# Output projection moved to split fp32r products with streamed loads, and the split norm's squares run one token group ahead

A Trainium2 kernel in raw Bass, reviewed for correctness before it was run.

## The reference

~~~python
import jax, jax.numpy as jnp
from jax import lax
import numpy as np
D_MODEL = 1024
BATCH = 1
SEQ = 1024
DEPTH = 2
GRID_W = 64
CTX_LEN = 256
MIX_W = D_MODEL
N_MIXERS = 4
GROUP_W = MIX_W // N_MIXERS
HEAD_DIM = 64
N_HEADS = GROUP_W // HEAD_DIM
GLA_DK = HEAD_DIM // 2
GLA_QK_W = N_HEADS * GLA_DK
GLA_RANK = 16
GLA_NORMALIZER = 16.0
GLA_CHUNK = 64
MLSTM_CHUNK = 64
CONV_K = 3
SGU_CHUNK = 128
D_FF = 256 * ((8 * D_MODEL // 3 + 255) // 256)
N_EXPERTS = 8
TOP_K = 2
D_FF_EXPERT = 7 * D_MODEL // 2
N_DENSE = (DEPTH + 1) // 2
N_MOE = DEPTH // 2
EPS = 1e-6
IN_SPLITS = (GLA_QK_W, GLA_QK_W, GROUP_W, GROUP_W, 2 * GLA_RANK,
             GROUP_W, GROUP_W, GROUP_W, GROUP_W, 4 * N_HEADS,
             GROUP_W, GROUP_W,
             GROUP_W)
REC_W = 2 * GLA_QK_W + 2 * GROUP_W + 2 * GLA_RANK + 4 * GROUP_W + 4 * N_HEADS
D_IN = REC_W + 3 * GROUP_W
F32 = jnp.float32
kernel_name = 'hybrid_parallel_mixer_dit_block'
def rmsnorm(x, g):
    x32 = x.astype(F32)
    y = x32 * lax.rsqrt(jnp.mean(x32 * x32, axis=-1, keepdims=True) + EPS)
    return (y * g.astype(F32)).astype(x.dtype)
def modulate(xn, shift, scale):
    return xn * (1 + scale) + shift
def heads(x, dh):
    b, t, _ = x.shape
    return x.reshape(b, t, -1, dh).transpose(0, 2, 1, 3)
def merge_heads(x):
    b, h, t, d = x.shape
    return x.transpose(0, 2, 1, 3).reshape(b, t, h * d)
def flip_t(x):
    return jnp.flip(x, axis=2)
def split_cols(p):
    parts, o = [], 0
    for s in IN_SPLITS:
        if o >= p.shape[-1]:
            break
        parts.append(p[..., o:o + s])
        o += s
    return parts
def conv2d_grid(x, w, rows, cols):
    b, t, ch = x.shape
    y = lax.conv_general_dilated(x.reshape(b, rows, cols, ch), w[:, :, None, :].astype(x.dtype),
                                 window_strides=(1, 1), padding='SAME',
                                 dimension_numbers=('NHWC', 'HWIO', 'NHWC'), feature_group_count=ch)
    return y.reshape(b, t, ch)
def gla_scan(q, k, v, log_a, s0, with_output):
    b, h, t, dk = q.shape
    dv = v.shape[-1]
    n = t // GLA_CHUNK
    q, k, log_a = (a.reshape(b, h, n, GLA_CHUNK, dk) for a in (q, k, log_a))
    v = v.reshape(b, h, n, GLA_CHUNK, dv)
    cum = jnp.cumsum(log_a, axis=3)
    cum_last = cum[:, :, :, -1:, :]
    upd = jnp.einsum('bhnld,bhnlv->bhndv', k * jnp.exp(cum_last - cum), v)
    decay = jnp.exp(cum_last[:, :, :, 0, :])
    def step(s, inp):
        d, u = inp
        return d[..., None] * s + u, s
    s_fin, s_prev = lax.scan(step, s0, (jnp.moveaxis(decay, 2, 0), jnp.moveaxis(upd, 2, 0)))
    if not with_output:
        return None, s_fin
    s_prev = jnp.moveaxis(s_prev, 0, 2)
    q_dec = q * jnp.exp(cum)
    mask = jnp.tril(jnp.ones((GLA_CHUNK, GLA_CHUNK), dtype=bool))
    scores = jnp.where(mask, jnp.einsum('bhnld,bhnsd->bhnls', q_dec, k * jnp.exp(-cum)), 0.0)
    o = jnp.einsum('bhnls,bhnsv->bhnlv', scores, v) + jnp.einsum('bhnld,bhndv->bhnlv', q_dec, s_prev)
    return o.reshape(b, h, t, dv), s_fin
def mlstm_scan(q, k, v, ig, lf, state, with_output):
    b, h, t, dk = q.shape
    dv = v.shape[-1]
    n = t // MLSTM_CHUNK
    L = MLSTM_CHUNK
    q, k = (a.reshape(b, h, n, L, dk) for a in (q, k))
    v = v.reshape(b, h, n, L, dv)
    ig, lf = (a.reshape(b, h, n, L) for a in (ig, lf))
    cum = jnp.cumsum(lf, axis=3)
    cum_last = cum[..., -1]
    w_end = cum_last[..., None] - cum + ig
    m_chunk = jnp.max(w_end, axis=-1)
    w_k = jnp.exp(w_end - m_chunk[..., None])
    upd_c = jnp.einsum('bhnl,bhnld,bhnlv->bhndv', w_k, k, v)
    upd_n = jnp.einsum('bhnl,bhnld->bhnd', w_k, k)
    def step(carry, inp):
        c_st, n_st, m_st = carry
        fl, mc, uc, un = inp
        m_new = jnp.maximum(fl + m_st, mc)
        a = jnp.exp(fl + m_st - m_new)
        g = jnp.exp(mc - m_new)
        c_new = a[..., None, None] * c_st + g[..., None, None] * uc
        n_new = a[..., None] * n_st + g[..., None] * un
        return (c_new, n_new, m_new), (c_st, n_st, m_st)
    xs = tuple(jnp.moveaxis(a, 2, 0) for a in (cum_last, m_chunk, upd_c, upd_n))
    fin, prev = lax.scan(step, state, xs)
    if not with_output:
        return None, fin
    c_prev, n_prev, m_prev = (jnp.moveaxis(a, 0, 2) for a in prev)
    mask = jnp.tril(jnp.ones((L, L), dtype=bool))
    d_log = jnp.where(mask, cum[..., :, None] - cum[..., None, :] + ig[..., None, :], -jnp.inf)
    inter_log = cum + m_prev[..., None]
    m_row = jnp.maximum(inter_log, jnp.max(d_log, axis=-1))
    s = jnp.exp(d_log - m_row[..., None]) * jnp.einsum('bhnld,bhnsd->bhnls', q, k)
    w_int = jnp.exp(inter_log - m_row)
    num = jnp.einsum('bhnls,bhnsv->bhnlv', s, v) + w_int[..., None] * jnp.einsum('bhnld,bhndv->bhnlv', q, c_prev)
    den = jnp.sum(s, axis=-1) + w_int * jnp.einsum('bhnld,bhnd->bhnl', q, n_prev)
    out = num / jnp.maximum(jnp.abs(den), jnp.exp(-m_row))[..., None]
    return out.reshape(b, h, t, dv), fin
def gla_inputs(parts, w_lr, b_lr):
    b, t, _ = parts[0].shape
    q = heads(parts[0], GLA_DK) * GLA_DK ** -0.5
    k = heads(parts[1], GLA_DK)
    v = heads(parts[2], HEAD_DIM)
    lr = parts[4].reshape(b, t, 2, GLA_RANK)
    la = jax.nn.log_sigmoid(jnp.einsum('btjr,jrd->jbtd', lr, w_lr) + b_lr[:, None, None, :]) / GLA_NORMALIZER
    return q, k, v, heads(la[0], GLA_DK), heads(la[1], GLA_DK)
def gla_output(o, g, norm_g):
    o = o * lax.rsqrt(jnp.mean(o * o, axis=-1, keepdims=True) + EPS)
    return merge_heads(o) * norm_g * jax.nn.silu(g)
def gla_mixer(parts, parts_c, w_lr, b_lr, norm_g, ctx_out):
    q, k, v, la_f, la_b = gla_inputs(parts, w_lr, b_lr)
    qc, kc, vc, lac_f, lac_b = gla_inputs(parts_c, w_lr, b_lr)
    s0 = jnp.zeros(qc.shape[:2] + (GLA_DK, HEAD_DIM), F32)
    oc_f, s_f = gla_scan(qc, kc, vc, lac_f, s0, ctx_out)
    oc_b, s_b = gla_scan(flip_t(qc), flip_t(kc), flip_t(vc), flip_t(lac_b), s0, ctx_out)
    o_f, _ = gla_scan(q, k, v, la_f, s_f, True)
    o_b, _ = gla_scan(flip_t(q), flip_t(k), flip_t(v), flip_t(la_b), s_b, True)
    out = gla_output(o_f + flip_t(o_b), parts[3], norm_g)
    out_c = gla_output(oc_f + flip_t(oc_b), parts_c[3], norm_g) if ctx_out else None
    return out, out_c
def mlstm_inputs(parts, conv_w, gate_b, rows, cols):
    b, t, _ = parts[5].shape
    qk = jax.nn.silu(conv2d_grid(jnp.concatenate([parts[5], parts[6]], axis=-1), conv_w, rows, cols))
    q = heads(qk[..., :GROUP_W], HEAD_DIM)
    k = heads(qk[..., GROUP_W:], HEAD_DIM) * HEAD_DIM ** -0.5
    v = heads(parts[7], HEAD_DIM)
    gates = (parts[9].reshape(b, t, 2, 2, N_HEADS) + gate_b).transpose(2, 3, 0, 4, 1)
    return (q, k, v, gates[0, 0], jax.nn.log_sigmoid(gates[0, 1]),
            gates[1, 0], jax.nn.log_sigmoid(gates[1, 1]))
def mlstm_mixer(parts, parts_c, conv_w, gate_b, rows, ctx_out):
    q, k, v, i_f, f_f, i_b, f_b = mlstm_inputs(parts, conv_w, gate_b, rows, GRID_W)
    qc, kc, vc, ic_f, fc_f, ic_b, fc_b = mlstm_inputs(parts_c, conv_w, gate_b, 1, parts_c[5].shape[1])
    nb, nh = qc.shape[:2]
    st0 = (jnp.zeros((nb, nh, HEAD_DIM, HEAD_DIM), F32), jnp.zeros((nb, nh, HEAD_DIM), F32),
           jnp.zeros((nb, nh), F32))
    hc_f, st_f = mlstm_scan(qc, kc, vc, ic_f, fc_f, st0, ctx_out)
    hc_b, st_b = mlstm_scan(flip_t(qc), flip_t(kc), flip_t(vc), flip_t(ic_b), flip_t(fc_b), st0, ctx_out)
    h_f, _ = mlstm_scan(q, k, v, i_f, f_f, st_f, True)
    h_b, _ = mlstm_scan(flip_t(q), flip_t(k), flip_t(v), flip_t(i_b), flip_t(f_b), st_b, True)
    out = jax.nn.sigmoid(parts[8]) * merge_heads(h_f + flip_t(h_b))
    out_c = jax.nn.sigmoid(parts_c[8]) * merge_heads(hc_f + flip_t(hc_b)) if ctx_out else None
    return out, out_c
def sgu(u, v, w_s, b_s):
    b, t, _ = v.shape
    mu = jnp.mean(v, axis=-1, keepdims=True)
    vn = (v - mu) * lax.rsqrt(jnp.mean((v - mu) ** 2, axis=-1, keepdims=True) + EPS)
    vg = vn.reshape(b, t // SGU_CHUNK, SGU_CHUNK, N_HEADS, HEAD_DIM)
    mixed = jnp.einsum('gls,bnsgc->bnlgc', w_s, vg) + b_s.T[:, :, None]
    return u * mixed.reshape(b, t, GROUP_W)
def fourier_mix(u):
    b, t, _ = u.shape
    ug = u.astype(F32).reshape(b, t, N_HEADS, HEAD_DIM)
    return jnp.fft.fft2(ug, axes=(1, 3), norm='ortho').real.reshape(b, t, GROUP_W)
def token_mixers(h, hc, w_in, gla_w_lr, gla_b_lr, gla_norm_g, mlstm_conv, mlstm_gate_b, sgu_w, sgu_b, ctx_out):
    rows = h.shape[1] // GRID_W
    parts = split_cols((h @ w_in).astype(F32))
    parts_c = split_cols((hc @ (w_in if ctx_out else w_in[:, :REC_W])).astype(F32))
    gla, gla_c = gla_mixer(parts, parts_c, gla_w_lr, gla_b_lr, gla_norm_g, ctx_out)
    ml, ml_c = mlstm_mixer(parts, parts_c, mlstm_conv, mlstm_gate_b, rows, ctx_out)
    sg = sgu(parts[10], parts[11], sgu_w, sgu_b)
    fo = fourier_mix(parts[12])
    mix = jnp.concatenate([gla, ml, sg, fo], axis=-1).astype(h.dtype)
    if not ctx_out:
        return mix, None
    sg_c = sgu(parts_c[10], parts_c[11], sgu_w, sgu_b)
    fo_c = fourier_mix(parts_c[12])
    mix_c = jnp.concatenate([gla_c, ml_c, sg_c, fo_c], axis=-1).astype(hc.dtype)
    return mix, mix_c
def swiglu(h, w_g, w_u, w_d):
    return (jax.nn.silu(h @ w_g) * (h @ w_u)) @ w_d
def moe_ffn(h, w_router, w_g, w_u, w_d):
    b, t, d = h.shape
    hf = h.reshape(-1, d)
    logits = (hf @ w_router).astype(F32)
    top_v, top_i = lax.top_k(logits, TOP_K)
    gates = jax.nn.softmax(top_v, axis=-1)
    flat_e = top_i.reshape(-1)
    order = jnp.argsort(flat_e)
    tok = order // TOP_K
    xs = hf[tok]
    sizes = jnp.bincount(flat_e, length=N_EXPERTS).astype(jnp.int32)
    g = lax.ragged_dot(xs, w_g, sizes)
    u = lax.ragged_dot(xs, w_u, sizes)
    y = lax.ragged_dot(jax.nn.silu(g) * u, w_d, sizes)
    y = y * gates.reshape(-1)[order][:, None].astype(y.dtype)
    return jnp.zeros_like(hf).at[tok].add(y).reshape(b, t, d)
def setup_inputs(seed: int = 0) -> dict:
    key = jax.random.key(seed)
    ks = jax.random.split(key, 25)
    nrm = jax.random.normal
    s = D_MODEL ** -0.5
    fbias = jnp.zeros((DEPTH, 2, 2, N_HEADS), F32).at[:, :, 1, :].set(jnp.linspace(3.0, 6.0, N_HEADS))
    return {
        'x': nrm(ks[0], (BATCH, SEQ, D_MODEL), F32),
        'c': nrm(ks[1], (BATCH, D_MODEL), F32),
        'ctx': nrm(ks[2], (BATCH, CTX_LEN, D_MODEL), F32),
        'c_ctx': nrm(ks[3], (D_MODEL,), F32),
        'w_ada': nrm(ks[4], (DEPTH, D_MODEL, 6 * D_MODEL), F32) * s,
        'b_ada': 0.02 * nrm(ks[5], (DEPTH, 6 * D_MODEL), F32),
        'norm_mix_g': 1.0 + 0.1 * nrm(ks[6], (DEPTH, D_MODEL), F32),
        'norm_ffn_g': 1.0 + 0.1 * nrm(ks[7], (DEPTH, D_MODEL), F32),
        'w_in': nrm(ks[8], (DEPTH, D_MODEL, D_IN), F32) * s,
        'w_out': nrm(ks[9], (DEPTH, MIX_W, D_MODEL), F32) * MIX_W ** -0.5,
        'gla_w_lr': nrm(ks[10], (DEPTH, 2, GLA_RANK, GLA_QK_W), F32) * GLA_RANK ** -0.5,
        'gla_b_lr': 0.1 * nrm(ks[11], (DEPTH, 2, GLA_QK_W), F32),
        'gla_norm_g': 1.0 + 0.1 * nrm(ks[12], (DEPTH, GROUP_W), F32),
        'mlstm_conv': nrm(ks[13], (DEPTH, CONV_K, CONV_K, 2 * GROUP_W), F32) / CONV_K,
        'mlstm_gate_b': fbias + 0.1 * nrm(ks[14], (DEPTH, 2, 2, N_HEADS), F32),
        'sgu_w': nrm(ks[15], (DEPTH, N_HEADS, SGU_CHUNK, SGU_CHUNK), F32) * SGU_CHUNK ** -0.5,
        'sgu_b': 1.0 + 0.1 * nrm(ks[16], (DEPTH, N_HEADS, SGU_CHUNK), F32),
        'ffn_w_gate': nrm(ks[17], (N_DENSE, D_MODEL, D_FF), F32) * s,
        'ffn_w_up': nrm(ks[18], (N_DENSE, D_MODEL, D_FF), F32) * s,
        'ffn_w_down': nrm(ks[19], (N_DENSE, D_FF, D_MODEL), F32) * D_FF ** -0.5,
        'moe_router': nrm(ks[20], (N_MOE, D_MODEL, N_EXPERTS), F32) * s,
        'moe_w_gate': nrm(ks[21], (N_MOE, N_EXPERTS, D_MODEL, D_FF_EXPERT), F32) * s,
        'moe_w_up': nrm(ks[22], (N_MOE, N_EXPERTS, D_MODEL, D_FF_EXPERT), F32) * s,
        'moe_w_down': nrm(ks[23], (N_MOE, N_EXPERTS, D_FF_EXPERT, D_MODEL), F32) * D_FF_EXPERT ** -0.5,
        'final_norm_g': 1.0 + 0.1 * nrm(ks[24], (D_MODEL,), F32),
    }
def reference(x, c, ctx, c_ctx, w_ada, b_ada, norm_mix_g, norm_ffn_g, w_in, w_out, gla_w_lr, gla_b_lr,
              gla_norm_g, mlstm_conv, mlstm_gate_b, sgu_w, sgu_b, ffn_w_gate, ffn_w_up, ffn_w_down,
              moe_router, moe_w_gate, moe_w_up, moe_w_down, final_norm_g):
    xc = ctx
    for l in range(DEPTH):
        ctx_out = l < DEPTH - 1
        mod = jnp.split(jax.nn.silu(c) @ w_ada[l] + b_ada[l], 6, axis=-1)
        mod_c = jnp.split(jax.nn.silu(c_ctx) @ w_ada[l] + b_ada[l], 6, axis=-1)
        sh1, sc1, g1, sh2, sc2, g2 = (m[:, None, :] for m in mod)
        csh1, csc1, cg1, csh2, csc2, cg2 = mod_c
        h = modulate(rmsnorm(x, norm_mix_g[l]), sh1, sc1)
        hc = modulate(rmsnorm(xc, norm_mix_g[l]), csh1, csc1)
        mix, mix_c = token_mixers(h, hc, w_in[l], gla_w_lr[l], gla_b_lr[l], gla_norm_g[l], mlstm_conv[l],
                                  mlstm_gate_b[l], sgu_w[l], sgu_b[l], ctx_out)
        x = x + g1 * (mix @ w_out[l])
        if ctx_out:
            xc = xc + cg1 * (mix_c @ w_out[l])
        h = modulate(rmsnorm(x, norm_ffn_g[l]), sh2, sc2)
        i = l // 2
        if l % 2 == 0:
            x = x + g2 * swiglu(h, ffn_w_gate[i], ffn_w_up[i], ffn_w_down[i])
            if ctx_out:
                hc = modulate(rmsnorm(xc, norm_ffn_g[l]), csh2, csc2)
                xc = xc + cg2 * swiglu(hc, ffn_w_gate[i], ffn_w_up[i], ffn_w_down[i])
        else:
            x = x + g2 * moe_ffn(h, moe_router[i], moe_w_gate[i], moe_w_up[i], moe_w_down[i])
            if ctx_out:
                hc = modulate(rmsnorm(xc, norm_ffn_g[l]), csh2, csc2)
                xc = xc + cg2 * moe_ffn(hc, moe_router[i], moe_w_gate[i], moe_w_up[i], moe_w_down[i])
    return rmsnorm(x, final_norm_g)
_drawn_inputs = setup_inputs
def setup_inputs(seed=0):
    import zlib
    import numpy as np
    out = dict(_drawn_inputs(seed))
    spreads = {}
    factors = {}
    for name, (base, spread) in spreads.items():
        noise = np.random.default_rng([zlib.crc32(name.encode()), seed]).standard_normal(out[name].shape)
        drawn = base * np.exp(spread * noise) if base else spread * noise
        out[name] = __import__('jax').numpy.asarray(drawn.astype(out[name].dtype))
    for name, factor in factors.items():
        out[name] = (out[name] * factor).astype(out[name].dtype)
    return out
~~~

## The kernel before

This version passed the check below.

Parts that the change does not touch are left out, as marked.

~~~python
from contextlib import ExitStack
import concourse.bass as bass
import numpy as np
from concourse import mybir
F32 = mybir.dt.float32
F32R = mybir.dt.float32r
I32 = mybir.dt.int32
U32 = mybir.dt.uint32
ACT = mybir.ActivationFunctionType
ALU = mybir.AluOpType
AX = mybir.AxisListType
P = 128
D = 1024
KD = D // P
CTX, SEQ = 256, 1024
T = CTX + SEQ
NT = T // P
NCT = CTX // P
GRID_W = 64
ROWS = SEQ // GRID_W
GROUPS = [(0, CTX), (CTX, 512), (CTX + 512, 512)]
NH, HD = 4, 64
GW = NH * HD
DFF = 2816
DFE = 3584
NE = 8
EPS = 1e-6
BIG = 1e30
UNIT = 2 * P
NUNIT = (2 * SEQ + NE * (UNIT - 1)) // UNIT
CST = {}
# ... lines 32 to 39 left out
NCST = _layout()
def constants():
# ... lines 42 to 48 left out
    put("negF", np.tile(np.where(s > l, BIG, 0.0), (1, 4)))
    put("negB", np.tile(np.where(s < l, BIG, 0.0), (1, 4)))
# ... lines 51 to 64 left out
    put("pref", np.tile(np.arange(NE, 0, -1.0), (P, 1)))
    put("koff", np.tile(UNIT * np.arange(NE * 1.0), (P, 1)))
    put("blk", np.tile(np.arange(NUNIT * 1.0), (P, 1)))
    put("half", np.tile(UNIT * np.arange(NUNIT * 1.0) + P, (P, 1)))
# ... lines 69 to 84 left out
class Phase:
# ... lines 86 to 90 left out
    def sb(self, name, shape, dt=F32):
        return self.stack.enter_context(self.nc.sbuf_tensor(f"{self.name}_{name}", shape, dt))
    def sem(self, name):
        s = self.stack.enter_context(self.nc.semaphore(f"{self.name}_{name}"))
# ... lines 95 to 287 left out
def phase_project(nc, io, S, l, hT, FM, TM, ctx_out):
# ... lines 289 to 306 left out
    NB = 8
    with Phase(nc, f"proj{l}") as ph:
# ... lines 309 to 320 left out
        with nc.Block() as block:
# ... lines 322 to 340 left out
            def _(pe):
                seen = -1
                for u, (i, kind, j, dst, a, n) in enumerate(units):
# ... lines 344 to 349 left out
                    for k in range(KD):
# ... lines 351 to 353 left out
                        else:
                            mm = nc.tensor.matmul(ps[:, u % NB, :], hT[:, k, a * P:(a + 1) * P], wring[:, i % 2, k, :],
                                                  start=(k == 0), stop=(k == KD - 1))
                    mm.then_inc(mm_done, 1)
            def evacuate(eng, copy, par):
                for u, (i, kind, j, dst, a, n) in enumerate(units):
                    if u % 2 != par:
                        continue
                    eng.wait_ge(mm_done, u + 1)
                    out = FM[:, dst, a:a + n] if kind == "fm" else TM[:, a, dst:dst + 512]
                    src = ps[:, u % NB, :n] if kind == "fm" else ps[:, u % NB, :]
                    copy(out, src).then_inc(ev[par], 1)
                eng.wait_ge(ev[par], (len(units) + 1 - par) // 2)
            @block.scalar
            def _(act):
# ... lines 369 to 372 left out
def phase_fourier(nc, io, S, l, FM, ctx_out):
    tiles = list(range(0 if ctx_out else NCT, NT))
    with Phase(nc, f"four{l}") as ph:
        Y = ph.sb("y", [P, NT, 512])
        dring = ph.sb("dft", [P, 3, 2, SEQ])
        dctx = ph.sb("dftc", [P, NCT, 2, CTX])
        Z = ph.sb("z", [P, 2, T])
# ... lines 380 to 383 left out
        with nc.Block() as block:
            @block.sync
            def _(sp):
# ... lines 387 to 393 left out
                a = 0 if ctx_out else CTX
                sp.dma_start(S["mixT_d"][:, 6:8, a:], Z[:, :, a:]).then_inc(st, 16)
                sp.wait_ge(st, 16)
            @block.tensor
            def _(pe):
                for i, n in enumerate(tiles):
# ... lines 400 to 404 left out
                    mm.then_inc(ymm, 1)
                pe.wait_ge(yev, len(tiles))
                for i in range(SEQ // P):
                    pe.wait_ge(dl[i % 3], 16 * (i // 3 + 1))
# ... lines 409 to 426 left out
            def _(dve):
# ... lines 428 to 435 left out
                if ctx_out:
                    dve.wait_ge(cdone, 1)
                    nc.vector.tensor_copy(Z[:, :, 0:CTX], ps[:, 6:8, :CTX]).then_inc(zev, 1)
def phase_sgu(nc, io, S, l, TM, ctx_out):
    tiles = list(range(0 if ctx_out else NCT, NT))
    with Phase(nc, f"sgu{l}") as ph:
# ... lines 442 to 451 left out
        with nc.Block() as block:
            @block.sync
            def _(sp):
                sp.dma_start(ws[:, :, :], io["sgu_w"][l].rearrange("g a b -> a g b")).then_inc(ld, 16)
                with nc.allow_non_contiguous_dma(reason="bias columns"):
                    sp.dma_start(bs[:, :], io["sgu_b"][l].rearrange("g a -> a g")).then_inc(ld, 16)
            @block.tensor
            def _(pe):
                pe.wait_ge(ld, 32)
                for g in range(NH):
                    t = nc.tensor.transpose(ps[:, 7, g * P:(g + 1) * P], ws[:, g, :], ident)
                t.then_inc(tr, 1)
                pe.wait_ge(wev, 1)
                pe.wait_ge(vn, len(tiles))
                for g in range(NH):
                    v0 = 1280 + g * HD
                    nc.tensor.matmul(ps[:, g, :].rearrange("p (n c) -> p n c", c=HD), wsT[:, g, :], TM[:, NCT:NT, v0:v0 + HD],
                                     start=True, stop=True).then_inc(mm_done, 1)
                if ctx_out:
                    for g in range(NH):
                        v0 = 1280 + g * HD
                        nc.tensor.matmul(ps[:, 4, g * P:(g + 1) * P].rearrange("p (n c) -> p n c", c=HD), wsT[:, g, :],
                                         TM[:, 0:NCT, v0:v0 + HD], start=True, stop=True).then_inc(mm_done, 1)
            @block.scalar
            def _(act):
                act.wait_ge(tr, 1)
                nc.scalar.copy(wsT[:, :, :], ps[:, 7, :].rearrange("p (g t) -> p g t", t=P)).then_inc(wev, 1)
                act.wait_ge(var, 1)
                nc.scalar.activation(rstd[:, t0:], rstd[:, t0:], ACT.Sqrt).then_inc(sd, 1)
            @block.vector
            def _(dve):
# ... lines 483 to 492 left out
                for n in tiles:
                    nc.vector.tensor_scalar(TM[:, n, 1280:1536], TM[:, n, 1280:1536], mv[:, n, 0:1], rstd[:, n:n + 1],
                                            ALU.subtract, ALU.mult).then_inc(vn, 1)
                dve.wait_ge(ld, 32)
                for g in range(NH):
                    dve.wait_ge(mm_done, g + 1)
                    u = TM[:, NCT:NT, 1024 + g * HD:1024 + (g + 1) * HD]
                    nc.vector.scalar_tensor_tensor(out=u, in0=ps[:, g, :].rearrange("p (n c) -> p n c", c=HD),
                                                   scalar=bs[:, g:g + 1], in1=u, op0=ALU.add, op1=ALU.mult).then_inc(done, 1)
                if ctx_out:
                    for g in range(NH):
                        dve.wait_ge(mm_done, 2 * NH)
                        u = TM[:, 0:NCT, 1024 + g * HD:1024 + (g + 1) * HD]
                        nc.vector.scalar_tensor_tensor(out=u, in0=ps[:, 4, g * P:(g + 1) * P].rearrange("p (n c) -> p n c", c=HD),
                                                       scalar=bs[:, g:g + 1], in1=u, op0=ALU.add, op1=ALU.mult).then_inc(done, 1)
                dve.wait_ge(done, 8 if ctx_out else 4)
def order(direction, j):
    if direction == 0:
        return j
    return NCT - 1 - j if j < NCT else NT - 1 - (j - NCT)
def phase_decays(nc, io, S, l, FM, M):
    with Phase(nc, f"dec{l}") as ph:
# ... lines 515 to 534 left out
        with nc.Block() as block:
            @block.sync
            def _(sp):
                sp.wait_ge(zer, 1)
                with nc.allow_non_contiguous_dma(reason="vectors as columns"):
                    for d in range(2):
                        sp.dma_start(wlr[64 + 16 * d:80 + 16 * d, d, :], io["gla_w_lr"][l, d]).then_inc(ld, 16)
                        sp.dma_start(blr[:, d:d + 1], io["gla_b_lr"][l, d].rearrange("(p a) -> p a", a=1)).then_inc(ld, 16)
                        for kind in range(2):
                            sp.dma_start(gb[32 * kind + 4 * d:32 * kind + 4 * d + 4, :],
                                         io["mlstm_gate_b"][l, d, kind].rearrange("(p a) -> p a", a=1)).then_inc(ld, 16)
            @block.gpsimd
            def _(pool):
# ... lines 548 to 552 left out
            def _(pe):
                pe.wait_ge(ld, 16 * 8)
                for d in range(2):
                    for g, (t0, n) in enumerate(GROUPS):
# ... lines 557 to 592 left out
            def _(dve):
                step = Chain(dve, ch_d)
                dve.wait_ge(ld, 16 * 8)
                dve.wait_ge(zmm, 1)
                for d in range(2):
# ... lines 598 to 671 left out
def phase_conv(nc, io, S, l, FM, TM, M):
    src, dst = [2, 3, 4, 5], [0, 1, 6, 7]
    with Phase(nc, f"conv{l}") as ph:
        w = ph.sb("w", [P, 4, 9])
        ld, ch, cv, done, vx = (ph.sem(n) for n in ("loaded", "dve_step", "convolved", "silu_done", "v_ready"))
        with nc.Block() as block:
            @block.sync
            def _(sp):
                with nc.allow_non_contiguous_dma(reason="taps as columns"):
                    for j in range(4):
                        sp.dma_start(w[:, j, :], io["mlstm_conv"][l].rearrange("a b d -> (a b) d")[:, j * P:(j + 1) * P]
                                     .rearrange("t p -> p t")).then_inc(ld, 16)
            @block.vector
            def _(dve):
                step = Chain(dve, ch)
                dve.wait_ge(ld, 64)
                for j in range(4):
                    x, y = FM[:, src[j], :], FM[:, dst[j], :]
# ... lines 690 to 706 left out
                for j in range(2):
                    dve.wait_ge(done, j + 1)
                    step(nc.vector.tensor_scalar(FM[:, dst[j], :], FM[:, dst[j], :], HD ** -0.5, None, ALU.mult))
            @block.scalar
            def _(act):
                for j in range(4):
                    act.wait_ge(cv, j + 1)
                    nc.scalar.activation(FM[:, dst[j], :], FM[:, dst[j], :], ACT.Silu).then_inc(done, 1)
                act.wait_ge(done, 4)
            @block.gpsimd
            def _(pool):
# ... lines 718 to 722 left out
def phase_scan(nc, io, S, l, FM, TM, M):
    U = 2 * NT
    with Phase(nc, f"scan{l}") as ph:
# ... lines 726 to 747 left out
        TR, SG, OG, KT, MB, SM, OI, OC = range(8)
# ... lines 749 to 754 left out
        with nc.Block() as block:
# ... lines 756 to 810 left out
            def _(act):
                for u in range(U):
# ... lines 813 to 815 left out
                    act.wait_ge(pe_tr, u + 1)
                    nc.scalar.copy(kdt[:, d, :], ps[:, KT, 0:P]).then_inc(a_kdt, 1)
                    act.wait_ge(pe_mb, u + 1)
                    for h in range(NH):
# ... lines 820 to 892 left out
def phase_mix_out(nc, io, S, l, TM, M, ctx_out):
    t0 = 0 if ctx_out else NCT
    tiles = list(range(t0, NT))
    with Phase(nc, f"mix{l}") as ph:
# ... lines 897 to 903 left out
        with nc.Block() as block:
            @block.sync
            def _(sp):
                sp.dma_start(ng[:, :], io["gla_norm_g"][l].rearrange("(a n) -> a n", a=1).to_broadcast([P, 256])).then_inc(ld, 16)
                for i, n in enumerate(tiles):
                    sp.wait_ge(ev, i + 1)
                    sp.dma_start(S["mixT_d"][:, 0:6, n * P:(n + 1) * P], turned[:, i % 2, :, :]).then_inc(st, 16)
                    sp.wait_ge(st, 16 * (i + 1))
            @block.scalar
            def _(act):
                nc.scalar.activation(sq[:, t0:, :], og[:, t0:, :], ACT.Square).then_inc(sqd, 1)
                nc.scalar.activation(TM[:, t0:, 768:1024], TM[:, t0:, 768:1024], ACT.Sigmoid).then_inc(gates, 1)
                nc.scalar.activation(TM[:, t0:, 256:512], TM[:, t0:, 256:512], ACT.Silu).then_inc(gates, 1)
                act.wait_ge(var, 1)
                nc.scalar.activation(ms[:, t0:, :], ms[:, t0:, :], ACT.Sqrt).then_inc(sd, 1)
            @block.gpsimd
            def _(pool):
                pool.wait_ge(gates, 1)
                nc.gpsimd.tensor_tensor(om[:, t0:, :], om[:, t0:, :], TM[:, t0:, 768:1024], ALU.mult).then_inc(gm, 1)
            @block.vector
            def _(dve):
                step = Chain(dve, ch)
                dve.wait_ge(sqd, 1)
                step(nc.vector.tensor_reduce(ms[:, t0:, :], sq[:, t0:, :].rearrange("p n (h c) -> p n h c", c=HD), AX.X, ALU.add))
                nc.vector.tensor_scalar(ms[:, t0:, :], ms[:, t0:, :], 1.0 / HD, EPS, ALU.mult, ALU.add).then_inc(var, 1)
                dve.wait_ge(sd, 1)
                step(nc.vector.reciprocal(ms[:, t0:, :], ms[:, t0:, :]))
                dve.wait_ge(ld, 16)
                dve.wait_ge(gates, 2)
                for n in tiles:
                    o = og[:, n, :].rearrange("p (h c) -> p h c", c=HD)
                    step(nc.vector.tensor_tensor(o, o, bc(ms[:, n, :], HD), ALU.mult))
                    step(nc.vector.tensor_tensor(og[:, n, :], og[:, n, :], ng[:, :], ALU.mult))
                    nc.vector.tensor_tensor(og[:, n, :], og[:, n, :], TM[:, n, 256:512], ALU.mult).then_inc(gd, 1)
                for i, n in enumerate(tiles):
                    dve.wait_ge(tr, i + 1)
                    if i >= 2:
                        dve.wait_ge(st, 16 * (i - 1))
                    nc.vector.tensor_copy(turned[:, i % 2, :, :].rearrange("p k t -> p (k t)"),
                                          ps[:, 2 * (i % 2):2 * (i % 2) + 2, :].rearrange("p b t -> p (b t)")[:, 0:6 * P]).then_inc(ev, 1)
            @block.tensor
            def _(pe):
                pe.wait_ge(gm, 1)
                for i, n in enumerate(tiles):
                    pe.wait_ge(gd, i + 1)
                    if i >= 2:
                        pe.wait_ge(ev, i - 1)
                    for k in range(6):
                        src = (og, om)[k // 2][:, n, (k % 2) * P:(k % 2 + 1) * P] if k < 4 else TM[:, n, 1024 + (k - 4) * P:1024 + (k - 3) * P]
                        x = nc.tensor.transpose(ps[:, 2 * (i % 2) + k // 4, (k % 4) * P:(k % 4 + 1) * P], src, ident)
                    x.then_inc(tr, 1)
def phase_out_proj(nc, io, S, l, groups):
    with Phase(nc, f"op{l}") as ph:
        xT = ph.sb("xT", [P, KD, T])
        mT = ph.sb("mT", [P, KD, T])
        w = ph.sb("w", [P, KD, D])
        ld, mm_done, done, st = (ph.sem(n) for n in ("loaded", "mm_done", "added", "stored"))
        ps, mod = S["ps"], S["mod"]
        a = groups[0][0]
        units = [(d, t0, n) for d in range(KD) for t0, n in groups]
        with nc.Block() as block:
            @block.sync
            def _(sp):
                sp.dma_start(w[:, :, :], io["w_out"][l].rearrange("(k p) n -> p k n", p=P)).then_inc(ld, 16)
                sp.dma_start(mT[:, :, a:], S["mixT_d"][:, :, a:]).then_inc(ld, 16)
                sp.dma_start(xT[:, :, a:], S["xT_d"][:, :, a:]).then_inc(ld, 16)
                for d in range(KD):
                    sp.wait_ge(done, (d + 1) * len(groups))
                    sp.dma_start(S["xT_d"][:, d, a:], xT[:, d, a:]).then_inc(st, 16)
                sp.wait_ge(st, 16 * KD)
            @block.tensor
            def _(pe):
                pe.wait_ge(ld, 48)
                for u, (d, t0, n) in enumerate(units):
                    if u >= 8:
                        pe.wait_ge(done, u - 7)
                    for k in range(KD):
                        x = nc.tensor.matmul(ps[:, u % 8, :n], w[:, k, d * P:(d + 1) * P], mT[:, k, t0:t0 + n], start=(k == 0), stop=(k == KD - 1))
                    x.then_inc(mm_done, 1)
            @block.vector
            def _(dve):
                dve.wait_ge(ld, 48)
                for u, (d, t0, n) in enumerate(units):
                    dve.wait_ge(mm_done, u + 1)
                    j = 1 if t0 < CTX else 0
                    nc.vector.scalar_tensor_tensor(out=xT[:, d, t0:t0 + n], in0=ps[:, u % 8, :n], scalar=mod[:, l, 16 + d, j:j + 1],
                                                   in1=xT[:, d, t0:t0 + n], op0=ALU.mult, op1=ALU.add).then_inc(done, 1)
def phase_norm_split(nc, S, name, xT, hh, hl, l, which, groups):
    with Phase(nc, name) as ph:
        sq = ph.sb("sq", [P, 4, 512])
        rstd = ph.sb("rstd", [P, 2, 512])
        xl, sq_ready, sq_used, var_ready, sd_ready, scaled, hi_ready, lo_ready, rst = (
            ph.sem(n) for n in ("x_loaded", "sq_ready", "sq_used", "var_ready", "sd_ready", "scaled", "hi_ready", "lo_ready", "rstd_ready"))
        ps, ones = S["ps"], S["c"]("ones")
        gmod, mod = S["gmod"], S["mod"]
        with nc.Block() as block:
            @block.sync
            def _(sp):
                for t0, n in groups:
                    sp.dma_start(xT[:, :, t0:t0 + n], S["xT_d"][:, :, t0:t0 + n]).then_inc(xl, 16)
            @block.scalar
            def _(act):
                act.wait_ge(xl, 16 * len(groups))
                for g, (t0, n) in enumerate(groups):
                    for k in range(KD):
                        q = g * KD + k
                        if q >= 4:
                            act.wait_ge(sq_used, q - 3)
                        nc.scalar.activation(sq[:, q % 4, :n], xT[:, k, t0:t0 + n], ACT.Square).then_inc(sq_ready, 1)
                    act.wait_ge(var_ready, g + 1)
                    nc.scalar.activation(rstd[:, g % 2, :n], rstd[:, g % 2, :n], ACT.Sqrt).then_inc(sd_ready, 1)
                    j = 1 if t0 < CTX else 0
                    for k in range(KD):
                        act.wait_ge(scaled, g * KD + k + 1)
                        nc.scalar.activation(hh[:, k, t0:t0 + n], xT[:, k, t0:t0 + n], ACT.Identity,
                                             bias=mod[:, l, 24 * which + k, j:j + 1]).then_inc(hi_ready, 1)
            @block.tensor
            def _(pe):
                for g, (t0, n) in enumerate(groups):
                    for k in range(KD):
                        q = g * KD + k
                        pe.wait_ge(sq_ready, q + 1)
                        nc.tensor.matmul(ps[:, g, :n], ones, sq[:, q % 4, :n], start=(k == 0), stop=(k == KD - 1)).then_inc(sq_used, 1)
            @block.vector
            def _(dve):
                for g, (t0, n) in enumerate(groups):
                    j = 1 if t0 < CTX else 0
                    dve.wait_ge(sq_used, (g + 1) * KD)
                    if g >= 2:
                        dve.wait_ge(scaled, KD * (g - 1))
                    nc.vector.tensor_scalar(rstd[:, g % 2, :n], ps[:, g, :n], 1.0 / D, EPS, ALU.mult, ALU.add).then_inc(var_ready, 1)
                    dve.wait_ge(sd_ready, g + 1)
                    nc.vector.reciprocal(rstd[:, g % 2, :n], rstd[:, g % 2, :n]).then_inc(rst, 1)
                    dve.wait_ge(rst, g + 1)
                    for k in range(KD):
                        nc.vector.scalar_tensor_tensor(
                            out=xT[:, k, t0:t0 + n], in0=xT[:, k, t0:t0 + n], scalar=gmod[:, l, which, j, k:k + 1],
                            in1=rstd[:, g % 2, :n], op0=ALU.mult, op1=ALU.mult).then_inc(scaled, 1)
                    for k in range(KD):
                        dve.wait_ge(hi_ready, g * KD + k + 1)
                        dve.wait_ge(scaled, g * KD + k + 1)
                        nc.vector.scalar_tensor_tensor(
                            out=hl[:, k, t0:t0 + n], in0=xT[:, k, t0:t0 + n], scalar=mod[:, l, 24 * which + k, j:j + 1],
                            in1=hh[:, k, t0:t0 + n].bitcast(F32), op0=ALU.add, op1=ALU.subtract).then_inc(lo_ready, 1)
                dve.wait_ge(lo_ready, KD * len(groups))
def phase_ffn_up(nc, io, S, hh, hl):
    NC = DFF // P
    with Phase(nc, "up") as ph:
        wst = ph.sb("wst", [P, 2, 2, KD, P])
        wh = ph.sb("wh", [P, 2, 2, KD, P], F32R)
        wlo = ph.sb("wl", [P, 2, 2, KD, P], F32R)
        sil = ph.sb("sil", [P, 3, 512])
        a = ph.sb("a", [P, 2, T])
        wl = [ph.sem(f"w_loaded{s}") for s in range(2)]
        st = [ph.sem(f"a_stored{s}") for s in range(2)]
# ... lines 1059 to 1062 left out
        with nc.Block() as block:
# ... lines 1064 to 1071 left out
            def _(pe):
                pe.sem_inc(wused, 2)
                with pe.Fori(0, NC // 2) as i:
                    for s in range(2):
                        pe.wait_ge(split, i * 2 + (s + 3))
                        for g, (t0, n) in enumerate(GROUPS):
                            pe.wait_ge(used, i * 6 + (3 * s + g + 1))
                            for kind, done in ((0, g_done), (1, u_done)):
                                for k in range(KD):
                                    for j, (w, h) in enumerate(((wh, hh), (wh, hl), (wlo, hh))):
                                        x = nc.tensor.matmul(ps[:, 2 * g + kind, :n], w[:, s, kind, k, :], h[:, k, t0:t0 + n],
                                                             start=(k == 0 and j == 0), stop=(k == KD - 1 and j == 2))
                                x.then_inc(done, 1)
                        pe.wait_ge(u_done, i * 6 + 3 * (s + 1))
                        pe.sem_inc(wused, 1)
            @block.scalar
            def _(act):
                for s in range(2):
                    act.sem_inc(st[s], 16)
                def weights_hi(i, s):
                    act.wait_ge(wl[s], i * 32 + 32)
                    act.wait_ge(wused, i * 2 + (s + 1))
                    nc.scalar.copy(wh[:, s, :, :, :], wst[:, s, :, :, :]).then_inc(hi, 1)
                def store(i, s):
                    act.wait_ge(used, i * 6 + (3 * s + 6))
# ... lines 1097 to 1113 left out
            def _(dve):
                dve.sem_inc(used, 3)
                dve.sem_inc(split, 2)
                def weights_lo(i, s):
                    dve.wait_ge(hi, i * 2 + (s + 1))
                    nc.vector.tensor_tensor(wlo[:, s, :, :, :].rearrange("p a k n -> p (a k n)"), wst[:, s, :, :, :].rearrange("p a k n -> p (a k n)"),
                                            wh[:, s, :, :, :].rearrange("p a k n -> p (a k n)").bitcast(F32), ALU.subtract).then_inc(split, 1)
                def chunks(i, last):
                    for s in range(2):
# ... lines 1123 to 1133 left out
def phase_ffn_down(nc, io, S):
    NC = DFF // P
    with Phase(nc, "down") as ph:
# ... lines 1137 to 1154 left out
        with nc.Block() as block:
            @block.sync
            def _(sp):
                sp.dma_start(x[:, :, :], S["xT_d"]).then_inc(xl, 16)
                def load(i, s, g, first, last):
                    t0, n = GROUPS[g]
# ... lines 1161 to 1166 left out
            def _(pe):
                pe.sem_inc(used, 2)
                def products(i, s, g, first, last):
                    n = GROUPS[g][1]
                    pe.wait_ge(split, i * 2 + (g * NC + s + 3))
                    for d in range(KD):
                        if first and g:
                            pe.wait_ge(added, KD * (g - 1) + d + 1)
                        for j, (w, aa) in enumerate(((wh, ah), (wh, alo), (wlo, ah))):
                            mm = nc.tensor.matmul(ps[:, d, :n], w[:, s, d * P:(d + 1) * P], aa[:, s, :n],
# ... lines 1177 to 1181 left out
            def _(act):
                def parts_hi(i, s, g, first, last):
# ... lines 1184 to 1186 left out
                    nc.scalar.copy(wh[:, s, :], wst[:, s, :])
                    nc.scalar.copy(ah[:, s, :n], ast[:, s, :n]).then_inc(hi, 1)
                for g in range(3):
                    over_chunks(act, parts_hi, g)
                for g, (t0, n) in enumerate(GROUPS):
                    act.wait_ge(added, KD * (g + 1))
                    act.dma_start(S["xT_d"][:, :, t0:t0 + n], x[:, :, t0:t0 + n]).then_inc(st, 16)
                act.wait_ge(st, 48)
            @block.vector
            def _(dve):
                dve.sem_inc(split, 2)
                def parts_lo(i, s, g, first, last):
                    n = GROUPS[g][1]
                    dve.wait_ge(hi, i * 2 + (g * NC + s + 1))
                    nc.vector.tensor_tensor(wlo[:, s, :], wst[:, s, :], wh[:, s, :].bitcast(F32), ALU.subtract)
                    nc.vector.tensor_tensor(alo[:, s, :n], ast[:, s, :n], ah[:, s, :n].bitcast(F32), ALU.subtract).then_inc(split, 1)
                for g, (t0, n) in enumerate(GROUPS):
                    over_chunks(dve, parts_lo, g)
                    dve.wait_ge(used, NC * (g + 1) + 2)
                    dve.wait_ge(xl, 16)
                    j = 1 if t0 < CTX else 0
                    for d in range(KD):
                        nc.vector.scalar_tensor_tensor(out=x[:, d, t0:t0 + n], in0=ps[:, d, :n], scalar=mod[:, 0, 40 + d, j:j + 1],
                                                       in1=x[:, d, t0:t0 + n], op0=ALU.mult, op1=ALU.add).then_inc(added, 1)
def phase_route(nc, io, S, hT, R):
    NX = SEQ // P
    with Phase(nc, "route") as ph:
        wr = ph.sb("wr", [P, KD, NE])
        L = ph.sb("L", [P, NX, NE])
# ... lines 1216 to 1237 left out
        with nc.Block() as block:
            @block.sync
            def _(sp):
# ... lines 1241 to 1243 left out
                with nc.allow_non_contiguous_dma(reason="a column set as a vector"):
                    sp.dma_start(cols(S["g2_d"]), S["mod"][:, 1, 40:48, 0]).then_inc(g2s, 16)
                sp.wait_ge(g2s, 16)
            @block.tensor
# ... lines 1248 to 1269 left out
            def _(dve):
# ... lines 1271 to 1282 left out
                nc.vector.tensor_tensor(both[:, :, :], sel[:, 0, :, :], sel[:, 1, :, :], ALU.add).then_inc(sel_ready, 1)
                nc.vector.tensor_tensor(ex[:, :], m[:, 1, :], m[:, 0, :], ALU.subtract).then_inc(dif, 1)
                dve.wait_ge(exr, 1)
                step(nc.vector.tensor_scalar(r[:, :], ex[:, :], 1.0, None, ALU.add))
# ... lines 1287 to 1333 left out
def phase_experts(nc, io, S, R):
    W = 2 * P
    NP = DFE // W
    with Phase(nc, "moe") as ph:
# ... lines 1338 to 1348 left out
        KINDS = ("gate", "up", "down")
# ... lines 1350 to 1365 left out
        with nc.Block() as block:
# ... lines 1367 to 1391 left out
            def _(pe):
# ... lines 1393 to 1402 left out
                with pe.Fori(0, NUNIT) as b:
                    second = pe.value_load(R["second"][0:1, bass.ds(b, 1)], min_val=0, max_val=1)
                    def up(kind, p, tiles):
                        pe.wait_ge(split[kind], b * NP + (p + 3))
                        h, l = weights(wh, kind, p), weights(wlo, kind, p)
                        for i in range(tiles):
                            t = slice(i * P, (i + 1) * P)
                            for k in range(KD):
                                for j, (xx, w) in enumerate(((xh, h), (xh, l), (xl, h))):
                                    x = nc.tensor.matmul(ps[:, 2 * kind + p % 2, i * W:(i + 1) * W], xx[:, k, t], w[:, k, :],
                                                         start=(k == 0 and j == 0), stop=(k == KD - 1 and j == 2))
                        x.then_inc(done[kind], 1)
                    def turn_product(p, tiles):
                        pe.wait_ge(prod, b * NP + (p + 3))
# ... lines 1417 to 1420 left out
                    def down(p, tiles):
# ... lines 1422 to 1426 left out
                        for i in range(tiles):
                            for c in range(2):
                                for j, (aa, w) in enumerate(((ah, h), (ah, l), (al, h))):
                                    for half in range(2):
                                        x = nc.tensor.matmul(ps[:, Y0 + 2 * i + half, :], aa[:, i, c, :], w[:, c, half * 512:(half + 1) * 512],
                                                             start=(p == 0 and c == 0 and j == 0), stop=(p == NP - 1 and c == 1 and j == 2))
                        x.then_inc(done[2], 1)
                    def step(p, tiles):
                        if p < NP:
# ... lines 1436 to 1461 left out
            def _(act):
                act.sem_inc(silu, 2)
                def rows_hi(n0, s):
                    bank, i, kh = turn_bank(s)
                    act.wait_ge(xtr, n0 + (s + 1))
                    nc.scalar.copy(xh[:, 4 * kh:4 * kh + 4, i * P:(i + 1) * P], ps[:, bank, :].rearrange("p (k t) -> p k t", t=P)).then_inc(xhr, 1)
                for s in range(4):
                    rows_hi(0, s)
                with act.Fori(0, NUNIT) as b:
                    def weights_hi(kind, p):
                        if p < NP:
                            act.wait_ge(wl[p % 2][kind], b * (16 * (NP // 2)) + 16 * (p // 2 + 1))
                            act.wait_ge(done[kind], b * NP + (p + 1))
                            nc.scalar.copy(weights(wh, kind, p), weights(wst, kind, p)).then_inc(hi[kind], 1)
                    def product_hi(p):
                        act.wait_ge(tr, b * NP + (p + 1))
                        nc.scalar.copy(ah[:, :, :, :], ps[:, 2 + p % 2, :].rearrange("p (i c t) -> p i c t", i=2, c=2)).then_inc(ahr, 1)
                    for kind, p in ((0, 0), (1, 0), (0, 1), (2, 0), (1, 1)):
                        weights_hi(kind, p)
                    for p in range(NP):
                        act.wait_ge(done[0], b * NP + (p + 3))
                        act.wait_ge(prod, b * NP + (p + 2))
                        nc.scalar.activation(sil[:, :], ps[:, p % 2, :], ACT.Silu).then_inc(silu, 1)
# ... lines 1485 to 1493 left out
            def _(dve):
# ... lines 1495 to 1499 left out
                def rows_lo(n0, s):
                    bank, i, kh = turn_bank(s)
                    dve.wait_ge(xhr, n0 + (s + 1))
                    o = (slice(None), slice(4 * kh, 4 * kh + 4), slice(i * P, (i + 1) * P))
                    nc.vector.tensor_tensor(xl[o], ps[:, bank, :].rearrange("p (k t) -> p k t", t=P), xh[o].bitcast(F32), ALU.subtract).then_inc(xlr, 1)
                for s in range(4):
                    rows_lo(0, s)
                with dve.Fori(0, NUNIT) as b:
                    def weights_lo(kind, p):
                        if p < NP:
                            dve.wait_ge(hi[kind], b * NP + (p + 1))
                            nc.vector.tensor_tensor(weights(wlo, kind, p), weights(wst, kind, p), weights(wh, kind, p).bitcast(F32),
                                                    ALU.subtract).then_inc(split[kind], 1)
                    def product_lo(p):
                        dve.wait_ge(ahr, b * NP + (p + 1))
                        nc.vector.tensor_tensor(al[:, :, :, :], ps[:, 2 + p % 2, :].rearrange("p (i c t) -> p i c t", i=2, c=2),
                                                ah[:, :, :, :].bitcast(F32), ALU.subtract).then_inc(alr, 1)
                    for kind, p in ((0, 0), (1, 0), (0, 1), (2, 0), (1, 1)):
                        weights_lo(kind, p)
                    for p in range(NP):
                        if p >= 1:
                            product_lo(p - 1)
                        dve.wait_ge(silu, b * NP + (p + 3))
                        dve.wait_ge(done[1], b * NP + (p + 3))
                        nc.vector.tensor_tensor(a[:, :, :, :].rearrange("p i c f -> p (i c f)"), sil[:, :], ps[:, 2 + p % 2, :], ALU.mult).then_inc(prod, 1)
                        weights_lo(0, p + 2)
# ... lines 1526 to 1528 left out
                    for s in range(4):
                        rows_lo(b * 4 + 4, s)
                    dve.wait_ge(done[2], b * NP + (NP + 2))
                    dve.wait_ge(yfree, b + 1)
                    for i in range(2):
                        x = nc.vector.tensor_copy(y[:, i, :], ps[:, Y0 + 2 * i:Y0 + 2 * i + 2, :].rearrange("p b t -> p (b t)"))
                    x.then_inc(yev, 1)
def phase_final(nc, io, S, R):
    NX = SEQ // P
    with Phase(nc, "fin") as ph:
# ... lines 1539 to 1549 left out
        with nc.Block() as block:
            @block.sync
            def _(sp):
                sp.dma_start(xT[:, :, :], S["xT_d"][:, :, CTX:]).then_inc(ld, 16)
                sp.dma_start(g2[:, :], S["g2_d"].rearrange("(a n) -> a n", a=1).to_broadcast([P, D])).then_inc(ld, 16)
                sp.dma_start(fg[:, :], io["final_norm_g"].rearrange("(a n) -> a n", a=1).to_broadcast([P, D])).then_inc(ld, 16)
                for n in range(NX):
                    sp.wait_ge(od, n + 1)
# ... lines 1558 to 1570 left out
            def _(pe):
                pe.wait_ge(ld, 48)
                for n in range(NX):
                    if n >= 2:
# ... lines 1575 to 1588 left out
            def _(dve):
                step = Chain(dve, ch)
                dve.wait_ge(ld, 48)
                for n in range(NX):
                    s = n % 2
# ... lines 1594 to 1608 left out
INPUTS = ["x", "c", "ctx", "c_ctx", "w_ada", "b_ada", "norm_mix_g", "norm_ffn_g", "w_in", "w_out", "gla_w_lr", "gla_b_lr",
          "gla_norm_g", "mlstm_conv", "mlstm_gate_b", "sgu_w", "sgu_b", "ffn_w_gate", "ffn_w_up", "ffn_w_down", "moe_router",
          "moe_w_gate", "moe_w_up", "moe_w_down", "final_norm_g", "cst", "dft_seq", "dft_ctx"]
def build(nc, io):
    S = {name: nc.dram_tensor(name, shape, F32, kind="Internal").ap() for name, shape in
         (("xT_d", (P, KD, T)), ("mixT_d", (P, KD, T)), ("xs_d", ((NUNIT + 1) * UNIT, D)), ("ys_d", (NUNIT * UNIT, D)), ("g2_d", (D,)), ("a_d", (P, DFF // P, T)))}
    with ExitStack() as top:
        def sb(stack, name, shape, dt=F32):
            return stack.enter_context(nc.sbuf_tensor(name, shape, dt))
        S["ps"] = top.enter_context(nc.psum_tensor("ps", [P, 8, 512], F32))
# ... lines 1619 to 1622 left out
        R = {"slot": sb(top, "slot", [P, 2, SEQ // P], I32), "gate": sb(top, "gate", [P, 2, SEQ // P]),
# ... lines 1624 to 1626 left out
        for l in range(2):
            ctx_out = l == 0
            groups = GROUPS if ctx_out else GROUPS[1:]
            with ExitStack() as lay:
                FM = sb(lay, f"FM{l}", [P, 9, T])
                TM = sb(lay, f"TM{l}", [P, NT, 1536])
# ... lines 1633 to 1639 left out
                M = {}
# ... lines 1641 to 1673 left out
def kernel(**inputs):
# ... lines 1675 to 1679 left out
    for name in INPUTS:
        a = shapes[name] if name in shapes else np.ascontiguousarray(inputs[name])
        arrays["in_" + name] = a
        io[name] = nc.dram_tensor("in_" + name, a.shape, mybir.dt.from_np(a.dtype), kind="ExternalInput").ap()
    io["out"] = nc.dram_tensor("out", (1, SEQ, D), F32, kind="ExternalOutput").ap()
# ... lines 1685 to 1688 left out
~~~

## The change

The output projection replaces its full fp32 matmuls by three fp32r products per k-tile: high by high, low by high, and high by low. ScalarE rounds the high parts of the weights and of the mixed activations, and VectorE subtracts to get the low parts. Weight parts live in a two-slot ring by output tile, and the low part of the activations overwrites the loaded activations to save space. Loads are waited on per token group, and the split norm computes the squares of the next group before it finishes the current one, so that TensorE starts sooner and idles less.

~~~diff
--- before.py
+++ after.py
@@ -954,63 +954,107 @@
                     x.then_inc(tr, 1)
 def phase_out_proj(nc, io, S, l, groups):
     with Phase(nc, f"op{l}") as ph:
         xT = ph.sb("xT", [P, KD, T])
-        mT = ph.sb("mT", [P, KD, T])
+        mh = ph.sb("mix_hi", [P, KD, T], F32R)
+        mT = ph.sb("mix", [P, KD, T])
+        ml = mT[:, :, :].bitcast(F32R)
         w = ph.sb("w", [P, KD, D])
-        ld, mm_done, done, st = (ph.sem(n) for n in ("loaded", "mm_done", "added", "stored"))
+        wp = ph.sb("w_parts", [P, 2, 2, KD, P], F32R)
+        w_ld, x_ld = ph.sem("w_loaded"), ph.sem("x_loaded")
+        m_ld = [ph.sem(f"mix_loaded{g}") for g in range(len(groups))]
+        mh_ready, ml_ready, wh_ready, wlo_ready, mm_done, done, st = (
+            ph.sem(n) for n in ("mix_hi_ready", "mix_lo_ready", "w_hi_ready", "w_lo_ready", "mm_done", "added", "stored"))
         ps, mod = S["ps"], S["mod"]
-        a = groups[0][0]
-        units = [(d, t0, n) for d in range(KD) for t0, n in groups]
+        a, G = groups[0][0], len(groups)
         with nc.Block() as block:
             @block.sync
             def _(sp):
-                sp.dma_start(w[:, :, :], io["w_out"][l].rearrange("(k p) n -> p k n", p=P)).then_inc(ld, 16)
-                sp.dma_start(mT[:, :, a:], S["mixT_d"][:, :, a:]).then_inc(ld, 16)
-                sp.dma_start(xT[:, :, a:], S["xT_d"][:, :, a:]).then_inc(ld, 16)
+                sp.dma_start(w[:, :, :], io["w_out"][l].rearrange("(k p) n -> p k n", p=P)).then_inc(w_ld, 16)
+                for g, (t0, n) in enumerate(groups):
+                    sp.dma_start(mT[:, :, t0:t0 + n], S["mixT_d"][:, :, t0:t0 + n]).then_inc(m_ld[g], 16)
+                sp.dma_start(xT[:, :, a:], S["xT_d"][:, :, a:]).then_inc(x_ld, 16)
                 for d in range(KD):
-                    sp.wait_ge(done, (d + 1) * len(groups))
+                    sp.wait_ge(done, (d + 1) * G)
                     sp.dma_start(S["xT_d"][:, d, a:], xT[:, d, a:]).then_inc(st, 16)
                 sp.wait_ge(st, 16 * KD)
             @block.tensor
             def _(pe):
-                pe.wait_ge(ld, 48)
-                for u, (d, t0, n) in enumerate(units):
-                    if u >= 8:
-                        pe.wait_ge(done, u - 7)
-                    for k in range(KD):
-                        x = nc.tensor.matmul(ps[:, u % 8, :n], w[:, k, d * P:(d + 1) * P], mT[:, k, t0:t0 + n], start=(k == 0), stop=(k == KD - 1))
-                    x.then_inc(mm_done, 1)
+                for d in range(KD):
+                    pe.wait_ge(wlo_ready, d + 1)
+                    for g, (t0, n) in enumerate(groups):
+                        u = d * G + g
+                        if d == 0:
+                            pe.wait_ge(ml_ready, g + 1)
+                        if u >= 8:
+                            pe.wait_ge(done, u - 7)
+                        for k in range(KD):
+                            for q, (i, m) in enumerate(((0, mh), (1, mh), (0, ml))):
+                                x = nc.tensor.matmul(ps[:, u % 8, :n], wp[:, d % 2, i, k, :], m[:, k, t0:t0 + n],
+                                                     start=(k == 0 and q == 0), stop=(k == KD - 1 and q == 2))
+                        x.then_inc(mm_done, 1)
+            @block.scalar
+            def _(act):
+                def weights_hi(d):
+                    if d >= 2:
+                        act.wait_ge(mm_done, G * (d - 1))
+                    nc.scalar.copy(wp[:, d % 2, 0, :, :], w[:, :, d * P:(d + 1) * P]).then_inc(wh_ready, 1)
+                act.wait_ge(w_ld, 16)
+                weights_hi(0)
+                weights_hi(1)
+                for g, (t0, n) in enumerate(groups):
+                    act.wait_ge(m_ld[g], 16)
+                    nc.scalar.copy(mh[:, :, t0:t0 + n], mT[:, :, t0:t0 + n]).then_inc(mh_ready, 1)
+                for d in range(2, KD):
+                    weights_hi(d)
             @block.vector
             def _(dve):
-                dve.wait_ge(ld, 48)
-                for u, (d, t0, n) in enumerate(units):
-                    dve.wait_ge(mm_done, u + 1)
-                    j = 1 if t0 < CTX else 0
-                    nc.vector.scalar_tensor_tensor(out=xT[:, d, t0:t0 + n], in0=ps[:, u % 8, :n], scalar=mod[:, l, 16 + d, j:j + 1],
-                                                   in1=xT[:, d, t0:t0 + n], op0=ALU.mult, op1=ALU.add).then_inc(done, 1)
+                def weights_lo(d):
+                    dve.wait_ge(wh_ready, d + 1)
+                    nc.vector.tensor_tensor(wp[:, d % 2, 1, :, :], w[:, :, d * P:(d + 1) * P],
+                                            wp[:, d % 2, 0, :, :].bitcast(F32), ALU.subtract).then_inc(wlo_ready, 1)
+                weights_lo(0)
+                weights_lo(1)
+                for g, (t0, n) in enumerate(groups):
+                    dve.wait_ge(mh_ready, g + 1)
+                    nc.vector.tensor_tensor(ml[:, :, t0:t0 + n], mT[:, :, t0:t0 + n], mh[:, :, t0:t0 + n].bitcast(F32),
+                                            ALU.subtract).then_inc(ml_ready, 1)
+                dve.wait_ge(x_ld, 16)
+                for d in range(KD):
+                    if 1 <= d < KD - 1:
+                        weights_lo(d + 1)
+                    for g, (t0, n) in enumerate(groups):
+                        dve.wait_ge(mm_done, d * G + g + 1)
+                        j = 1 if t0 < CTX else 0
+                        nc.vector.scalar_tensor_tensor(out=xT[:, d, t0:t0 + n], in0=ps[:, (d * G + g) % 8, :n], scalar=mod[:, l, 16 + d, j:j + 1],
+                                                       in1=xT[:, d, t0:t0 + n], op0=ALU.mult, op1=ALU.add).then_inc(done, 1)
 def phase_norm_split(nc, S, name, xT, hh, hl, l, which, groups):
     with Phase(nc, name) as ph:
         sq = ph.sb("sq", [P, 4, 512])
         rstd = ph.sb("rstd", [P, 2, 512])
-        xl, sq_ready, sq_used, var_ready, sd_ready, scaled, hi_ready, lo_ready, rst = (
-            ph.sem(n) for n in ("x_loaded", "sq_ready", "sq_used", "var_ready", "sd_ready", "scaled", "hi_ready", "lo_ready", "rstd_ready"))
+        xl = [ph.sem(f"x_loaded{g}") for g in range(len(groups))]
+        sq_ready, sq_used, var_ready, sd_ready, scaled, hi_ready, lo_ready, rst = (
+            ph.sem(n) for n in ("sq_ready", "sq_used", "var_ready", "sd_ready", "scaled", "hi_ready", "lo_ready", "rstd_ready"))
         ps, ones = S["ps"], S["c"]("ones")
         gmod, mod = S["gmod"], S["mod"]
         with nc.Block() as block:
             @block.sync
             def _(sp):
-                for t0, n in groups:
-                    sp.dma_start(xT[:, :, t0:t0 + n], S["xT_d"][:, :, t0:t0 + n]).then_inc(xl, 16)
+                for g, (t0, n) in enumerate(groups):
+                    sp.dma_start(xT[:, :, t0:t0 + n], S["xT_d"][:, :, t0:t0 + n]).then_inc(xl[g], 16)
             @block.scalar
             def _(act):
-                act.wait_ge(xl, 16 * len(groups))
-                for g, (t0, n) in enumerate(groups):
+                def squares(g, t0, n):
+                    act.wait_ge(xl[g], 16)
                     for k in range(KD):
                         q = g * KD + k
                         if q >= 4:
                             act.wait_ge(sq_used, q - 3)
                         nc.scalar.activation(sq[:, q % 4, :n], xT[:, k, t0:t0 + n], ACT.Square).then_inc(sq_ready, 1)
+                squares(0, *groups[0])
+                for g, (t0, n) in enumerate(groups):
+                    if g + 1 < len(groups):
+                        squares(g + 1, *groups[g + 1])
                     act.wait_ge(var_ready, g + 1)
                     nc.scalar.activation(rstd[:, g % 2, :n], rstd[:, g % 2, :n], ACT.Sqrt).then_inc(sd_ready, 1)
                     j = 1 if t0 < CTX else 0
                     for k in range(KD):
~~~

## The check

The check is the build for the chip, then a run in the instruction-level simulator with its race detector on. The run must end, and the outputs must be finite and agree with the reference within bounds. The ways it can end:

A. it passes
B. a data race: two accesses to the same memory (SBUF, PSUM or DRAM) that nothing orders, a PSUM bank conflict among them
C. a semaphore race: a wait that different increments can meet, or an increment or clear that is not ordered with a wait and can change what the wait sees
D. deadlock or hang: instructions wait on each other for ever, whether the build finds the cycle, the simulator stops, or the run times out
E. NaN or inf turns up in an output or on the way
F. wrong values: finite, but they differ from the reference by more than the check allows
G. a read of memory that was never written or still holds another tile's data, or an access out of bounds
H. the build refuses the kernel: no space, an operand or instruction that the hardware rules do not allow, or a check of the builder such as low-precision accumulation
I. the chip stops the program with an error

## The review, before the run

**Aliased buffer `mix`.** This place deserves the least trust. `ml = mT[:, :, :].bitcast(F32R)` lets four parties touch the same bytes. The DMA writes group g and increments `m_ld[g]`. ScalarE waits on it, copies to `mh` and increments `mh_ready`. VectorE does `dve.wait_ge(mh_ready, g + 1)` before subtracting in place, so the load and ScalarE's read are both behind it. TensorE waits `ml_ready >= g + 1` in its d = 0 trip, which also covers `mh`. The in-place subtract uses the same start and strides for input and output.

The open question is the build. This memory is written once as F32 by the DMA and once as F32R by VectorE, then feeds an F32R matmul. The F32R operand tensors of the kernel before whose declarations are shown, `wh` and `wlo` in `phase_ffn_up`, have their own F32R buffers. A verifier that judged a buffer by all its writers could object. No shown line or rule says one does, and the operand's own access dtype is F32R.

**Weight ring `wp`, slot d % 2.** ScalarE refills the high half for d >= 2 after `act.wait_ge(mm_done, G * (d - 1))`, which means all units of d-2 have finished. Those matmuls waited `wlo_ready >= d - 1`, so VectorE's read of the old high half is also finished. The low half is rewritten only after `wh_ready >= d + 1`, which sits behind the same `mm_done`. `wlo_ready` reaches 8: two up front, then d+1 = 2..7 for d = 1..6.

**Deadlock, out projection.** At trip d VectorE needs `wh_ready >= d + 2`, hence `mm_done >= G*d`. Those matmuls need `wlo_ready` up to d, already posted, and `done` up to d*G-8, while VectorE has already posted d*G. With G = 3, unit 8 waits `done >= 1`, posted in trip 0. G = 2 works the same way. ScalarE's activation copies come before `weights_hi(2)`, so nothing circles.

**PSUM in the projection.** Bank u % 8 is reused after `done >= u - 7`, which is exactly unit u-8. `start` falls only on k = 0, q = 0 and `stop` on k = 7, q = 2. A bank holds one open group at a time.

**Loads and stores.** `w_ld`, `x_ld` and each `m_ld[g]` count a single DMA, so no wait can be met by another transfer. The `xT` stores wait `(d + 1) * G`, as before.

**Split norm.** ScalarE now runs squares(0), squares(1), finish 0, squares(2), finish 1, finish 2. Squares depend only on `xl[g]` and `sq_used`. TensorE waits only on `sq_ready` and writes bank g. The last square of group 1, q = 15, waits `sq_used >= 12`, which TensorE reaches without VectorE. VectorE may read bank g while TensorE writes bank g+1, a different bank. VectorE scales group g of `xT` only after `sq_used >= (g + 1) * KD`, so those squares are finished. Squares of g+1 read other columns. The `rstd` slot still waits `scaled >= KD * (g - 1)`.

**Overlap of loads with compute.** The group loads write columns disjoint from those being processed, although they interleave in address. `phase_ffn_down` already stores `x[:, :, t0:t0 + n]` while other groups can still be updated, so such strided disjoint accesses have a precedent.

**Space.** `xT`, `mix_hi` and `mix` take 40 KiB each per partition, `w` 32 and `w_parts` 16: 168 KiB. `phase_project` holds `hT` 40, FM 45, TM 60 and a 32 KiB weight ring, about 177 KiB, and it fits. FM and TM cannot be live during the projection, since the old 112 KiB plus 105 would exceed the usable 208 KiB given by the Trainium skill's SBUF page. Another live buffer in the omitted caller is a small residual risk.

**Shapes and numerics.** `w[:, :, d*P:(d+1)*P]` and each `wp` part are [128, 8, 128]. Each matmul has n <= 512. The three-product split is the one the FFN already uses, so only low by low is dropped. Router ties move little.

A 0.68, B 0.03, C 0.01, D 0.02, E 0.01, F 0.04, G 0.01, H 0.19, I 0.01
Forecast: A

## The result

The version passed the check.

## Why

The pass agrees with what the code orders. In each risky place a wait by code covers the reuse.

**Aliased `mix` buffer.** `ml = mT[:, :, :].bitcast(F32R)` puts the low part over its own source. For group g the order is one chain:
- The DMA increments `m_ld[g]`.
- ScalarE waits on it and copies to `mh`.
- VectorE does `dve.wait_ge(mh_ready, g + 1)` and subtracts in place.
- TensorE waits `ml_ready >= g + 1` in its d = 0 trip.

Input and output of the subtract name the same elements, so no element is overwritten before its own use. Had VectorE waited on `m_ld[g]` instead, it could have overwritten `mT` while ScalarE was still copying it, and read `mh` before it was written. That slip was not run. The build also accepted a buffer that the DMA writes as F32 and VectorE writes as F32R before a matmul reads it.

**Weight ring `wp`.** Slot d % 2 is refilled after `act.wait_ge(mm_done, G * (d - 1))`. For d = 2 and G = 3 that is 3, all units of d = 0. For d = 7 it is 18, all units through d = 5. VectorE writes the low half only after `wh_ready >= d + 1`, behind the same wait. TensorE's `pe.wait_ge(wlo_ready, d + 1)` covers both halves, since VectorE posts it after it has read the high half. With `G * (d - 2)` the d = 2 refill would wait for 0 and race the matmuls of d = 0. That was not run.

**Progress.** VectorE reaches `weights_lo(d + 1)` in trip d, after it has evacuated trips 0 to d-1. It has therefore already seen `mm_done >= G*d`, the value ScalarE needs for `weights_hi(d + 1)`. No cycle can close there. The low parts number two up front and six in trips 1 to 6, eight in all, which meets TensorE's last wait.

**PSUM.** Unit u reuses bank u % 8 after `done >= u - 7`, which includes unit u-8. In the norm, TensorE may now write bank g+1 while VectorE reads bank g. These are different banks.

**Norm run-ahead.** `squares(g + 1)` needs only `xl[g + 1]` and `sq_used`, and TensorE posts `sq_used` after waiting on `sq_ready` alone. VectorE scales group g in place only after `sq_used >= (g + 1) * KD`, so that group's squares have been read. With one semaphore per group load, a wait of 16 can be met by that load only. One shared semaphore waited at 16 * (g + 1) could be met in part by a later load. That was not run.

**Space.** The projection's own tensors are 40 + 40 + 40 + 32 + 16 = 168 KiB per partition. The build found room, so whatever else the omitted caller keeps alive fits beside them.

**Not settled.** The run gives no error figures, so the margin left by dropping low by low is unknown. Whether fewer products would have stayed within bounds was not run. No timing is shown, so the intended gain is not shown either.

## On a chip

The PSUM bank separation and the per-load semaphores agree with the rules measured on trn2 in the Trainium skill's PSUM and DMA pages, so the ordering rests on the code and those pages. How closely the chip's F32R rounding and products match the simulator's, and whether the change is faster, rests on nothing shown.

## The review in hindsight

The forecast was right. The deciding step was tracing the aliased buffer and the ring to their waits, together with the progress argument that VectorE at trip d "has already posted d*G".

The largest doubt, H at 0.19, rested mainly on the mixed F32 and F32R writers, with space as a small residual. The review said correctly that no printed rule forbids this, and only the build could close it.

One step was weaker than it reads. "FM and TM cannot be live during the projection" was drawn from 112 + 105 KiB exceeding 208. That rules out only both at once. FM alone gives 112 + 45 = 157 KiB before the change and TM alone gives 172, and each is below 208. After the change they would give 213 and 228, which are not. The comparison with `phase_project` shows that 168 KiB is plausible, not that nothing else is live. The review did leave a residual risk for the omitted caller, and the passing build closes it.

## What to carry to other kernels

When a buffer is overwritten in place under a second dtype, follow every reader of the old bytes to the wait that precedes the overwrite, and treat acceptance by the build as a separate question. When a wait for all loads becomes a wait per group, give each load in flight its own semaphore: by the Trainium skill's DMA page, a later transfer's early increments can otherwise meet an earlier transfer's count. For space, add each buffer that might be live to the new total, alone and with any others that may be live at the same time; showing that two cannot be live together does not exclude either one.
